# A change to a kernel

A Trainium2 kernel in raw Bass. Each change is traced through the code before it is run; then its result is given, and at the end why.

## The inputs

From the reference program:

~~~python
D_MODEL = 2048
BATCH = 1
SEQ = 256
DEPTH = 1
BLOCK = 128
N_BRANCH = 4
BRANCH_W = D_MODEL // 4
A_HEADS = 4
A_HD = BRANCH_W // (2 * A_HEADS)
B_WIDTH = BRANCH_W
B_BLOCKS = 8
B_CONV = 4
B_C = 8.0
C_HEADS = 4
C_HD = BRANCH_W // C_HEADS
D_HEADS = 8
D_KV = 2
D_GROUP = D_HEADS // D_KV
D_HD = BRANCH_W // D_HEADS
WINDOW = 128
D_FF = -(-8 * D_MODEL // (3 * 256)) * 256
IN_SIZES = (
    2 * A_HEADS * A_HD, 2 * A_HEADS * A_HD, 2 * A_HEADS * A_HD,
    B_WIDTH, B_WIDTH,
    C_HEADS * C_HD, C_HEADS * C_HD, C_HEADS * C_HD, C_HEADS,
    D_HEADS * D_HD, D_KV * D_HD, D_KV * D_HD,
    N_BRANCH * D_MODEL,
)
IN_COLS = sum(IN_SIZES)
RMS_EPS = 1e-6
NEG_INF = -1e30
HEAD_DIM = 128
N_MEM = 256
GRID_W = 64
DIL_PAIRS = ((128, 1), (512, 4), (2048, 16))
A_HEADS_PER_GROUP = 2
A_HEADS_2 = A_HEADS_PER_GROUP * len(DIL_PAIRS)
A_BLOCK = 64
B_Q_HEADS = 6
B_KV_HEADS = 2
B_QBLOCK = 128
ROPE_THETA = 10000.0
N_BRANCH_2 = 3
REL_BUCKETS = 32
REL_MAX_DIST = 1024
def setup_inputs(seed=0):
    out = dict(first_inputs(seed))
    for name, value in second_inputs(seed + 1).items():
        if name != "x":
            out[name + "_2"] = value
    return out
def setup_inputs(seed=0):
    import zlib
    import numpy as np
    out = dict(_drawn_inputs(seed))
    spreads = {}
    factors = {'b_gate': 8.0,
     'diff_lk1': 3.684,
     'diff_lq2': 3.863,
     'diff_subln': 5.655,
     'lru_ba': 8.0,
     'lru_bx': 8.0,
     'swa_sinks': 8.0,
     'norm_ffn': 3.802,
     'g_mix_2': 5.373,
     'g_qa_2': 8.0,
     'g_ka_2': 8.0,
     'g_qb_2': 8.0,
     'g_kb_2': 8.0,
     'g_mem_2': 8.0,
     'g_qc_2': 8.0,
     'g_kc_2': 8.0,
     'g_ffn_2': 8.0}
    for name, (base, spread) in spreads.items():
        noise = np.random.default_rng([zlib.crc32(name.encode()), seed]).standard_normal(out[name].shape)
        drawn = base * np.exp(spread * noise) if base else spread * noise
        out[name] = jnp.asarray(drawn.astype(out[name].dtype))
    for name, factor in factors.items():
        out[name] = (out[name] * factor).astype(out[name].dtype)
    return out
~~~

## The kernel

This version passes the check below. Parts that the changes do not touch are left out, as marked.

~~~python
import math
from contextlib import ExitStack
import numpy as np
import concourse.bass as bass
from concourse import mybir
F32 = mybir.dt.float32
F32R = mybir.dt.float32r
BF16 = mybir.dt.bfloat16
ALU = mybir.AluOpType
ACT = mybir.ActivationFunctionType
AX = mybir.AxisListType.X
P = 128
SEQ = 256
D = 2048
KT = D // P
BW = 512
NB = D // BW
# ... lines 18 to 21 left out
RAW_SLOTS, PART_SLOTS = 3, 4
# ... lines 23 to 26 left out
KB = 1024
class Line:
    def __init__(self, sem):
        self.sem, self.count, self.queue, self.seen = sem, 0, [], {}
    def wait(self, *tickets):
        for sem, value in tickets:
            if self.seen.get(sem.name, 0) < value:
                self.seen[sem.name] = value
                self.queue.append(lambda e, s=sem, v=value: e.wait_ge(s, v))
    def run(self, instruction):
        self.queue.append(instruction)
    def do(self, instruction):
        self.count += 1
        self.queue.append(lambda e: instruction(e).then_inc(self.sem, 1))
        return (self.sem, self.count)
# ... lines 42 to 44 left out
class Slot:
    def __init__(self, view):
        self.view, self._users, self.held = view, [], False
    @property
    def users(self):
        return self._users
    @users.setter
    def users(self, tickets):
        self._users, self.held = tickets, False
# ... lines 54 to 78 left out
def build(nc, dram, out):
    ctx = ExitStack()
    with ctx:
        sem_of = {n: ctx.enter_context(nc.semaphore(f"done_{n}")) for n in ("pe", "act", "dve", "pool")}
        pe, act, dve, pool = (Line(sem_of[n]) for n in ("pe", "act", "dve", "pool"))
        sp = Line(None)
        raw_landed = [ctx.enter_context(nc.semaphore(f"raw_landed{i}")) for i in range(RAW_SLOTS)]
        def load(line, to, of, sem_name=None, count=[0]):
            count[0] += 1
            sem = ctx.enter_context(nc.semaphore(sem_name or f"load{count[0]}"))
            line.run(lambda e: e.dma_start(to, of).then_inc(sem, 16))
            return (sem, 16)
        class Port:
            def __init__(self, line, name):
                self.line, self.n = line, 0
                self.sem = ctx.enter_context(nc.semaphore(name))
            def move(self, to, of):
                if self.n:
                    self.line.wait((self.sem, 16 * self.n))
                self.n += 1
                self.line.run(lambda e: e.dma_start(to, of).then_inc(self.sem, 16))
                return (self.sem, 16 * self.n)
# ... lines 101 to 104 left out
        def place(name, shape, dtype, offset):
            return nc.alloc_sbuf_tensor_at(name, [P, *shape], dtype, offset=offset)
        X_AT, RAW_AT = region(16 * KB), region(RAW_SLOTS * 8 * KB)
        HI_AT, LO_AT = region(PART_SLOTS * 4 * KB), region(PART_SLOTS * 4 * KB)
        U_AT, R_AT, Q_AT = region(32 * KB), region(48 * KB), region(48 * KB)
        resid = place("resid", [2, D], F32, X_AT)
# ... lines 111 to 113 left out
        class Split:
# ... lines 115 to 118 left out
            def wrote(self, tiles, tickets, parts=1):
                for k in tiles:
                    self.ready.setdefault(k, []).append(tickets)
# ... lines 122 to 128 stand in the diff
                return self.parts if k in self.ready else 1
        def small(name, shape, dtype=F32):
            size = int(np.prod(shape)) * (4 if dtype != BF16 else 2)
            return place(name, shape, dtype, region((size + 31) // 32 * 32))
        ident = small("ident", [P])
        diag_mask = small("diag_mask", [P])
        ones = small("ones", [SEQ])
        junk = small("junk", [BW], BF16)
        gains = small("gains", [6, KT])
        lru_cols = small("lru_cols", [8, 4])
        stats = small("stats", [192])
        tab1_at = region(3 * KB)
# ... lines 141 to 147 left out
        onehot4 = small("onehot4", [4])
        sink_rows = small("sink_rows", [8])
# ... lines 150 to 157 stand in the diff
                turn[kind] += 1
            slot = slots[turn[kind] % len(slots)]
            turn[kind] += 1
            pe.wait(*slot.users)
            slot.held = True
            return slot
        def matmul(o, w, x, start=True, stop=True):
            pe.run(lambda e: e.matmul(o, w, x, start=start, stop=stop, skip_group_check=True))
        def matmul_done(o, w, x, start=True, stop=True):
            return pe.do(lambda e: e.matmul(o, w, x, start=start, stop=stop, skip_group_check=True))
# ... lines 168 to 172 left out
        def tt(line, o, a, b, op):
            return line.do(lambda e: e.tensor_tensor(o, a, b, op))
        def ts(line, o, a, s1, op0, s2=None, op1=None):
            if op1 is None:
                return line.do(lambda e: e.tensor_scalar(o, a, s1, None, op0))
            return line.do(lambda e: e.tensor_scalar(o, a, s1, s2, op0, op1))
        def stt(o, a, s, b, op0, op1):
            return dve.do(lambda e: e.scalar_tensor_tensor(o, a, s, b, op0, op1))
        def activate(o, a, func, **kw):
            return act.do(lambda e: e.activation(o, a, func, **kw))
        def scaled(o, a, scale):
            return activate(o, a, ACT.Copy, scale=scale)
# ... lines 185 to 196 left out
        def columns(n):
            used_stats[0] += n
            assert used_stats[0] <= 192
            return stats[:, used_stats[0] - n:used_stats[0]]
        junk_written = []
        def square_sum(a, o, ready=()):
            act.wait(*ready, *junk_written)
            junk_written[:] = [activate(junk[:, 0:a.shape[1]], a, ACT.Square, accum_out=o)]
            return junk_written[0]
        def inverse_root(o, squares, n, ready):
            pool.wait(*ready)
# ... lines 208 to 213 stand in the diff
        fill_ones = pool.do(lambda e: e.memset(ones[:, :], 1.0))
        fill_half = pool.do(lambda e: e.memset(minus_half[:, :], -0.5))
        pool.wait(fill_half)
        one_row = pool.do(lambda e: e.memset(table[32:33, :], 1.0))
        pool.wait(one_row)
# ... lines 219 to 232 left out
        def load_next_chunk():
            c = stream["loaded"]
            if c >= len(chunks):
                return
            name, b, k, n, cols = chunks[c]
            slot = c % RAW_SLOTS
            if c >= RAW_SLOTS:
                sp.wait(*last_split[c - RAW_SLOTS])
            raw_loads[slot] += 1
            raw_ticket[c] = (raw_landed[slot], 16 * raw_loads[slot])
            to, of = raw[:, slot, 0:n * cols], dram[name][b, :, k * cols:(k + n) * cols]
            sp.run(lambda e: e.dma_start(to, of).then_inc(raw_landed[slot], 16))
            stream["loaded"] += 1
        def split_next_half():
# ... lines 247 to 258 left out
            if h + 1 == len(halves) or halves[h + 1][0] != c:
                last_split[c] = [t_hi, t_lo]
                load_next_chunk()
            stream["split"] += 1
# ... lines 263 to 277 stand in the diff
            assert (want, kb) == (name, b), (want, kb, name, b)
            stream["block"] += 1
            slot = take("acc", acc)
            v = slot.view
            for j in range(kn // HALF_KT):
# ... lines 283 to 286 left out
                for i in range(HALF_KT):
                    kt = HALF_KT * j + i
                    first, last = kt == 0, kt == kn - 1
                    pe.wait(*left.tickets(kt))
# ... lines 291 to 316 left out
        def put_tile_block(left, src, j, t, gain, ready):
            bank = take("misc", misc)
            pe.wait(*ready, ident_ready)
            done = turn_tiles(bank.view, [src[:, i * P:(i + 1) * P] for i in range(4)])
            o = slice(t * P, (t + 1) * P)
            if gain is None:
                pieces = [(left.hi[:, 4 * j:4 * j + 4, o], left.lo[:, 4 * j:4 * j + 4, o],
                           bank.view[:, :].rearrange("p (a b) -> p a b", a=4), None)]
            else:
                pieces = [(left.hi[:, k, o], left.lo[:, k, o], bank.view[:, (k - 4 * j) * P:(k - 4 * j + 1) * P],
                           gain[:, k:k + 1]) for k in range(4 * j, 4 * j + 4)]
                act.wait(gains_ready)
                dve.wait(gains_ready)
# ... lines 330 to 340 stand in the diff
                     ("head_gain_cols", head_gain_cols[:, :]), ("fox_bias", fox_bias[0:4, :]),
# ... lines 342 to 360 stand in the diff
        dqT, cqT, ckT = spot("dqT", 12, [4, SEQ]), spot("cqT", 16, [4, SEQ]), spot("ckT", 20, [4, SEQ])
        cv, dkT, cfT = spot("cv", 24, [2, BW]), spot("dkT", 28, [SEQ]), spot("cfT", 29, [SEQ])
        dv = spot("dv", 30, [2, P])
        lxT, lgT = spot("lxT", 32, [4, SEQ]), spot("lgT", 36, [4, SEQ])
        y_lru = Split("y_lru", 4, Q_AT + 24 * KB)
        y_diff = Split("y_diff", 4, Q_AT + 32 * KB)
        y_win = Split("y_win", 4, Q_AT + 40 * KB)
# ... lines 368 to 381 stand in the diff
        got_lg = keep(1, lgT)
        def log1p(o, e, s, s2, ready):
            dve.wait(*ready)
            t = ts(dve, s2, e, 2.0, ALU.add)
# ... lines 386 to 393 left out
            for k in (15, 13, 11, 9, 7, 5, 3):
                dve.wait(t)
                t = stt(o, o, 1.0 / k, s2, ALU.add, ALU.mult)
            dve.wait(t)
            t = stt(o, o, 1.0, s, ALU.add, ALU.mult)
# ... lines 399 to 412 stand in the diff
            soft, e, s, s2 = columns(4), columns(4), columns(4), columns(4)
            neg = columns(4)
            t = ts(dve, neg, lru_cols[:, 7, :], -1.0, ALU.mult)
# ... lines 416 to 488 left out
            dve.wait(root, ix)
# ... lines 490 to 501 left out
            t = stt(work[:, :, :], work[:, :, :], 0.5, lgT[:, :, :], ALU.mult, ALU.mult)
            got = split_store([(y_lru.hi[:, :, :], y_lru.lo[:, :, :], work[:, :, :], None)], [t])
# ... lines 504 to 520 stand in the diff
        SPANS = ((0, P), (P, 3 * P))
        def scores(q, k, more=None, ready=()):
            bank = take("misc", misc)
# ... lines 524 to 536 left out
        def exponents(p, src, neg_max, total, ready):
            act.wait(*ready)
            for qt, (a, b) in enumerate(SPANS):
                t = activate(p[:, a:b], src[:, a:b], ACT.Exp, bias=neg_max[:, qt:qt + 1],
                             accum_out=total[:, qt:qt + 1])
# ... lines 542 to 569 left out
        def diff_attention():
            pool.wait(*y_lru.tickets(0))
# ... lines 572 to 575 left out
            dve.wait(ld["subln_col"])
# ... lines 577 to 579 left out
            for h in range(4):
                slope = 2.0 ** (-8.0 * (h + 1) / 4)
                e_done = []
                for m in range(2):
# ... lines 584 to 587 left out
                    dve.wait(done, ld["c_dist_a"], *p.users, lam_ready)
# ... lines 589 to 628 left out
                c = scaled(y.view[:, :, :], o[:, 0:SEQ].rearrange("p (a b) -> p a b", a=2), 1.0)
                bank.users = [c]
                root = inverse_root(ss, ss, P, [t])
                yield
# ... lines 633 to 638 stand in the diff
                y.users = [done]
                act.wait(gain_ready)
                bank.users = split_store([(y_diff.hi[:, h, :], y_diff.lo[:, h, :], bank.view[:, 0:SEQ], sub_gain)],
# ... lines 642 to 644 left out
        def window_attention():
            neg_sink, es = columns(8), columns(4)
            dve.wait(ld["sinks"])
            ns_ready = ts(dve, neg_sink, sink_rows[:, :], -1.0, ALU.mult)
            for j in range(4):
                pTs = []
                for kv in range(2):
# ... lines 652 to 655 left out
                    nm, total = attn_stats[kv][:, 0:2], attn_stats[kv][:, 2:4]
                    bank, done = scores(dqT[rows, j, :], dkT[rows, :], ready=[*got_dq, got_dk])
                    dve.wait(done, ld["c_dist_d"], *p.users)
# ... lines 659 to 667 left out
                    t = tt(dve, total, total, es[:, 2 * kv:2 * kv + 2], ALU.add)
                    dve.wait(t)
                    t = dve.do(lambda e, total=total: e.reciprocal(total, total))
# ... lines 671 to 676 stand in the diff
                    yield
                bank = take("misc", misc)
                pe.wait(*pTs, got_dv)
# ... lines 680 to 689 left out
        def forget_attention():
# ... lines 691 to 694 left out
            dve.wait(got_cf, ld["fox_bias"], *y_diff.tickets(3), fill_ones, ld["c_onehot4"])
# ... lines 696 to 716 left out
            for h in range(4):
                p, pT = prob[h % 2], probT[h % 2]
                nm, total = attn_stats[h % 2][:, 0:2], attn_stats[h % 2][:, 2:4]
# ... lines 720 to 732 left out
                t = dve.do(lambda e, total=total: e.reciprocal(total, total))
# ... lines 734 to 739 stand in the diff
                bank = take("misc", misc)
                pe.wait(t, *got_cv)
                hs = slice(h * P, (h + 1) * P)
# ... lines 743 to 747 left out
                bank.users = split_store([(y_fox.hi[:, h, :], y_fox.lo[:, h, :], bank.view[:, 0:SEQ], None)], [done])
# ... lines 749 to 763 stand in the diff
                for c in range(NB):
                    gate = gate_slots[(n * NB + c) % 2]
                    bias_ready = read_gate.before(n, c, gate)
                    slot, done = stream_block(f"w_gates{suffix}", n * NB + c, left)
# ... lines 768 to 771 left out
                    cs = slice(c * BW, (c + 1) * BW)
# ... lines 773 to 783 left out
        gate_slots = [Slot(spot(f"gate{i}", 4 * i, [2, BW], Q_AT)) for i in range(2)]
        mixed = spot("mixed", 8, [2, D], Q_AT)
# ... lines 786 to 798 stand in the diff
        def mixed_to_left(left, pending):
            def after(c, m):
                def move():
# ... lines 802 to 808 stand in the diff
            mixed, gate_slots, BiasedGates(), mixed_to_left(merged, None))
        def residual_blocks(name, left, scale, squares, nxt, gain, extra=None):
            got = []
            for j in range(NB):
                slot, done = stream_block(name, j, left)
                cs = slice(j * BW, (j + 1) * BW)
# ... lines 815 to 821 left out
                if squares is not None:
                    act.wait(m)
                    for t in range(2):
                        s = square_sum(resid[:, t, cs], squares[:, NB * t + j:NB * t + j + 1])
                    got.append(s)
                    if nxt is not None:
                        def move(j=j, m=m, cs=cs):
# ... lines 829 to 843 stand in the diff
            for part, blocks in enumerate(FF_PARTS):
                hidden = Split(f"hidden_{down_n}{part}", 4 * FF_PARTS[0], R_AT)
                moves = []
                for j in range(blocks):
# ... lines 848 to 864 left out
                    def move(j=j, m=m, sig=sig, hidden=hidden):
                        for t in range(2):
                            put_tile_block(hidden, sig.view[:, t, :], j, t, None, [m])
                            if t:
# ... lines 869 to 875 stand in the diff
                block += blocks
            return ready
        v_left = Split("v", KT, U_AT)
        squares1 = columns(8)
        ready = residual_blocks("w_out", merged, 0.5, squares1, v_left, gains[:, 1, :])
        silu = [Slot(spot(f"silu{i}", 4 * i, [2, BW], Q_AT)) for i in range(2)]
        def ffn_rows(squares, ready):
            r = columns(2)
            half_r, half_r2 = columns(2), columns(2)
            root = row_root(squares, r, ready)
            dve.wait(root)
# ... lines 887 to 895 left out
        after_mix = merged.tickets(KT - 1)
        def memory_in():
            got = []
            for j in range(NB):
                for t in range(2):
                    b = mem_blocks[(2 * j + t) % 2]
                    pool.wait(*b.users, *after_mix)
                    t_in = mem_port[(2 * j + t) % 2].move(b.view[:, :], dram["mem"][t, :, j * BW:(j + 1) * BW])
                    yield
                    yield
                    act.wait(t_in, *after_mix)
                    s = square_sum(b.view[:, :], mem_squares[:, NB * t + j:NB * t + j + 1])
                    put_tile_block(mem_left, b.view, j, t, gains[:, 5, :], [t_in])
                    b.users = [s, *mem_left.ready[4 * j][-1]]
                    got.append(s)
                    yield
            mem_root.append(row_root(mem_squares, r_mem, got))
        mem_root = []
# ... lines 914 to 929 stand in the diff
        root = row_root(squares2, r1, ready)
        def block_norm():
            got = []
            u2_read = [t for k in range(KT) for t in u2.tickets(k)]
            for j in range(NB):
                row = final_row[j % 2]
                pool.wait(*row.users, *[t for k in range(KT) for t in mem_left.tickets(k)])
                r_in = row_port[j % 2].move(
                    row.view[:, :], dram["norm_final"][0:1, j * BW:(j + 1) * BW].partition_broadcast(P))
                dve.wait(r_in, root, *u2_read)
                act.wait(*u2_read)
                cs = slice(j * BW, (j + 1) * BW)
# ... lines 942 to 947 left out
                got.append(s)
                yield
            back = row_root(squares2, r2, got)
            dve.wait(back)
# ... lines 952 to 958 stand in the diff
        stage_m = [Slot(spot(f"stage_m{i}", 44 + 2 * i, [BW], Q_AT)) for i in range(2)]
# ... lines 960 to 969 stand in the diff
        dve.wait(ld["head_gain_cols"])
        q_gain = columns(4)
        q_gain_ready = ts(dve, q_gain, head_gain_cols[:, :], scale128, ALU.mult)
# ... lines 973 to 976 left out
        def head_norms(stages, heads, staged):
            rotary = heads[0][0] in ("qb", "kb")
            for t in range(2):
                st, ss = stages[t], head_ss[t]
                v4 = st.view[:, :].rearrange("p (a b) -> p a b", a=4)
                act.wait(staged[t], *turned.users)
                sq = activate(turned.view[:, :], st.view[:, :], ACT.Square)
                dve.wait(sq)
# ... lines 985 to 987 left out
                root = inverse_root(ss, ss, P, [s])
                yield
                dve.wait(root)
                s = tt(dve, v4, v4, ss.unsqueeze(2).to_broadcast([P, 4, P]), ALU.mult)
                src = st
                if rotary:
# ... lines 994 to 1008 left out
                    dve.wait(s, *turned.users)
# ... lines 1010 to 1015 left out
                    m2 = tt(dve, rope_work[:, :, :], x1, cos, ALU.mult)
                    dve.wait(m1, m2)
# ... lines 1018 to 1024 stand in the diff
                src.users = [done]
                act.wait(done, q_gain_ready, ld["head_gain_cols"])
# ... lines 1027 to 1039 left out
        def project_heads(name, b, left, row_scale, ready, stages, heads):
            slot, done = stream_block(name, b, left)
            if stages[0] in stage_task:
                finish(stage_task[stages[0]])
            act.wait(*ready, done)
            staged = []
            for t in range(2):
                act.wait(*stages[t].users)
# ... lines 1048 to 1054 stand in the diff
            act.wait(*ready, done)
            got = []
            for to, c0, b0, n in spans:
# ... lines 1058 to 1066 left out
        rr = r12_ready
        qc_task = project_heads("w_in2", 0, u2, r12, rr, stage, [("qc", i) for i in range(4)])
        prob2 = [Slot(spot(f"prob2_{i}", 40 + 2 * i, [2, SEQ])) for i in range(2)]
        prob2T = [Slot(spot(f"prob2T_{i}", 44 + 2 * i, [2, SEQ])) for i in range(2)]
        y_cross = Split("y_cross", 4, Q_AT + 36 * KB)
        y_gqa = Split("y_gqa", 6, Q_AT + 24 * KB)
        y_dil = Split("y_dil", 2, Q_AT + 44 * KB)
        stat2 = [columns(4), columns(4)]
        def dense_attention(n_heads, q, k, v, group, y, ready):
            for h in range(n_heads):
                kv = h // group
                p, pT = prob2[h % 2], prob2T[h % 2]
                nm, total = stat2[h % 2][:, 0:2], stat2[h % 2][:, 2:4]
                bank = take("misc", misc)
                pe.wait(*ready())
                for qt in range(2):
                    t = matmul_done(bank.view[:, qt * SEQ:(qt + 1) * SEQ], q[:, h, qt * P:(qt + 1) * P], k[:, kv, :],
                                    start=qt == 0)
                s = bank.view[:, :].rearrange("p (a b) -> p a b", a=2)
                dve.wait(t)
                t = dve.do(lambda e, nm=nm, s=s: e.tensor_reduce(nm, s, AX, ALU.max, negate=True))
                act.wait(t, *p.users)
                for qt in range(2):
                    t = activate(p.view[:, qt, :], s[:, qt, :], ACT.Exp, bias=nm[:, qt:qt + 1],
                                 accum_out=total[:, qt:qt + 1])
                bank.users = [t]
                yield
                dve.wait(t)
                t = dve.do(lambda e, total=total: e.reciprocal(total, total))
# ... lines 1096 to 1101 stand in the diff
                p.users = [done]
                yield
# ... lines 1104 to 1109 stand in the diff
                    done = matmul_done(bank.view[:, 0:SEQ], v[:, st, kv * P:(kv + 1) * P], pT.view[:, st, :],
                                       st == 0, st == 1)
                pT.users = [done]
                yield
                bank.users = split_store([(y.hi[:, h, :], y.lo[:, h, :], bank.view[:, 0:SEQ], None)], [done])
                y.wrote([h], bank.users)
# ... lines 1116 to 1166 stand in the diff
                hh, qt = divmod(i, 2)
                p = probd[i % 2]
                pool.wait(*p.users, *table_out)
# ... lines 1170 to 1175 left out
            for i in range(4):
# ... lines 1177 to 1180 left out
                nm, total = stat2[i % 2][:, 0:1], stat2[i % 2][:, 2:3]
# ... lines 1182 to 1196 left out
                dve.wait(t)
                t = dve.do(lambda e, total=total: e.reciprocal(total, total))
# ... lines 1199 to 1204 stand in the diff
                    done = turn_tiles(bank.view, [flat[:, (3 * half + n) * P:(3 * half + n + 1) * P] for n in range(3)])
                    act.wait(done, *pT.users)
                    c = scaled(pT.view[:, :, :, :].rearrange("p a b c -> p (a b c)")[:, 384 * half:384 * (half + 1)],
# ... lines 1208 to 1213 left out
                for n in range(6):
                    g, st = divmod(n, 2)
# ... lines 1216 to 1219 left out
                o = slice(qt * P, (qt + 1) * P)
                bank.users = split_store([(y_dil.hi[:, hh, o], y_dil.lo[:, hh, o], bank.view[:, 0:P], None)], [done])
# ... lines 1222 to 1233 stand in the diff
                return [g]
# ... lines 1235 to 1241 stand in the diff
        mix("2", u2, [(y_cross, 4, cross_task), (y_gqa, 6, gqa_task), (y_dil, 2, dil_task)],
            mixed, gate_slots, ScaledGates(), mixed_to_left(merged2, None))
        v2 = Split("v2", KT, U_AT)
        squares3 = columns(8)
        ready = residual_blocks("w_out2", merged2, 0.5, squares3, v2, gains[:, 4, :])
# ... lines 1247 to 1250 left out
        def store(j, m):
            sp.wait(m)
            cs = slice(j * BW, (j + 1) * BW)
# ... lines 1254 to 1260 stand in the diff
        block = ctx.enter_context(nc.Block())
        block.sync(sp.emit)
# ... lines 1263 to 1285 left out
    onehots = np.zeros((3, 33, 512), np.float32)
# ... lines 1287 to 1290 left out
        onehots[g, 32] = np.where(valid, 0.0, MASKED)
# ... lines 1292 to 1308 left out
    aq, ak, av, bx, bg, cq, ck, cv, cf, dq, dk, dv, gz = (w[:, a:b] for a, b in zip(at[:-1], at[1:]))
# ... lines 1310 to 1341 left out
    qa, ka, va, qb, kb, vb, qc, gz = (w[:, x:y] for x, y in zip(at[:-1], at[1:]))
# ... lines 1343 to 1362 left out
    dram = {n: nc.dram_tensor(f"in_{n}", v.shape, mybir.dt.from_np(v.dtype), kind="ExternalInput").ap()
            for n, v in arrays.items()}
    dram["scratch_bias"] = nc.dram_tensor("scratch_bias", (6, P, BW), F32, kind="Internal").ap()
    out = nc.dram_tensor("out_tokens", (2, P, D), F32, kind="ExternalOutput").ap()
    build(nc, dram, out)
    got = run_bass_kernel_spmd(nc, [{f"in_{n}": v for n, v in arrays.items()}], core_ids=[0])
    return got.results[0]["out_tokens"].reshape(1, SEQ, D)
~~~

## The check

Each version is built for the chip and then run in the instruction-level simulator with its race detector on. The run must end, and the outputs must be finite and agree with the reference within bounds. A version can fail by a data race, a semaphore race, a deadlock, NaN or inf, wrong values, a read of memory that it has not written, or a refusal by the build. The simulator fills memory that was never written with NaN and refuses most reads of bytes that still belong to an earlier tile. The race detector takes semaphore waits and drains, with what follows from them, as order. Queue order serves between TensorE's matmuls and transposes, except in the row-tile case below; on another engine it does not order a compute instruction's write after an earlier compute instruction's read, whatever the distance. It also counts as data races, when nothing orders them, two engines on one PSUM bank and 32-partition quadrant, reads included; two matmuls from different row tiles of one tiling mode into one bank and quadrant; and two Pool instructions in which different Q7 cores both read or both write the same 16 partitions, the cores being counted from each operand's start partition. A wait on an engine's compute instruction covers its earlier compute instructions. Most reads of SBUF or PSUM bytes last written under another tensor's name are refused, padding included.

## Change 1, to the kernel above

~~~diff
--- before.py
+++ after.py
@@ -122,7 +122,7 @@
                     self.parts = parts
             def tickets(self, k):
                 while len(self.ready.get(k, ())) < self.parts_of(k):
-                    assert background, "a left operand that nobody writes"
+                    assert movers or tasks, "a left operand that nobody writes"
                     step_background()
                 return [t for group in self.ready[k] for t in group]
             def parts_of(self, k):
@@ -150,8 +150,8 @@
         table = small("table", [6])
         minus_half = small("minus_half", [16])
         assert at[0] <= nc.sbuf_usable_end, (at[0], nc.sbuf_usable_end)
-        acc = [Slot(ctx.enter_context(nc.psum_tensor(f"acc{i}", [P, 2, BW], F32))) for i in range(3)]
-        misc = [Slot(ctx.enter_context(nc.psum_tensor(f"misc{i}", [P, BW], F32))) for i in range(2)]
+        acc = [Slot(ctx.enter_context(nc.psum_tensor(f"acc{i}", [P, 2, BW], F32))) for i in range(2)]
+        misc = [Slot(ctx.enter_context(nc.psum_tensor(f"misc{i}", [P, BW], F32))) for i in range(4)]
         turn = {"acc": 0, "misc": 0}
         def take(kind, slots):
             while slots[turn[kind] % len(slots)].held:
@@ -208,6 +208,11 @@
             t = ts(pool, o, squares, 1.0 / n, ALU.mult, EPS, ALU.add)
             pool.wait(t)
             return tt(pool, o, o, minus_half[:, 0:o.shape[1]], ALU.pow)
+        def row_root(squares, o, ready):
+            total = columns(2)
+            dve.wait(*ready)
+            t = dve.do(lambda e: e.tensor_reduce(total, squares.rearrange("p (t j) -> p t j", j=NB), AX, ALU.add))
+            return inverse_root(o, total, D, [t])
         const_ready = [load(pool, t[:, :] if len(t.shape) == 2 else t[:, :, :], dram[n], f"ld_{n}")
                        for t, n in ((ident, "c_ident"), (gains, "gains"))]
         ident_ready, gains_ready = const_ready
@@ -263,15 +268,16 @@
         def split_ahead(h):
             while stream["split"] < min(h + AHEAD + 1, len(halves)):
                 split_next_half()
-        background = []
+        movers, tasks = [], []
         def step_background():
-            if background:
-                try:
-                    next(background[0])
-                except StopIteration:
-                    background.pop(0)
+            for lane in (movers, tasks):
+                if lane and not lane[0].gi_running:
+                    try:
+                        next(lane[0])
+                    except StopIteration:
+                        lane.pop(0)
         def finish(task):
-            while task in background:
+            while task in movers or task in tasks:
                 step_background()
         def stream_block(name, b, left, feature_major=0):
             want, kb, k0, kn, cols = plan[stream["block"]]
@@ -330,11 +336,13 @@
             bank.users = split_store(pieces, [done])
             left.wrote(range(4 * j, 4 * j + 4), bank.users, parts=2)
         lhs = Split("u", KT, U_AT)
-        x_ready = []
-        for t in range(2):
-            x_ready.append(load(sp, resid[:, t, :], dram["x"][t], f"ld_x{t}"))
-        for _ in range(RAW_SLOTS):
-            load_next_chunk()
+        x_ready = {}
+        for j in range(NB):
+            for t in range(2):
+                cs = slice(j * BW, (j + 1) * BW)
+                x_ready[t, j] = load(sp, resid[:, t, cs], dram["x"][t, :, cs], f"ld_x{t}_{j}")
+            if j < RAW_SLOTS:
+                load_next_chunk()
         ld = {}
         for n, v in (("c_diag_mask", diag_mask[:, :]), ("c_dist_a", dist_a[:, :]), ("c_dist_d", dist_d[:, :]),
                      ("lru_cols", lru_cols[:, :, :]), ("subln_col", subln_col[:, :]),
@@ -342,19 +350,34 @@
                      ("c_onehot4", onehot4[0:4, :]), ("table", table[0:32, :])):
             ld[n] = load(pool, v, dram[n], f"ld_{n}")
         ld["sinks"] = load(pool, sink_rows[:, :], dram["sinks"].partition_broadcast(P), "ld_sinks")
-        scaled_x = place("scaled_x", [2, D], F32, Q_AT)
-        squares = columns(2)
-        r_mix = columns(2)
-        for t in range(2):
-            act.wait(x_ready[t])
-            big_junk = place(f"big_junk{t}", [D], F32, R_AT + t * 8 * KB)
-            sq = activate(big_junk[:, :], resid[:, t, :], ACT.Square, accum_out=squares[:, t:t + 1])
-            root = inverse_root(r_mix[:, t:t + 1], squares[:, t:t + 1], D, [sq])
-            for j in range(NB):
-                dve.wait(root, x_ready[t])
-                cs = slice(j * BW, (j + 1) * BW)
-                m = ts(dve, scaled_x[:, t, cs], resid[:, t, cs], r_mix[:, t:t + 1], ALU.mult)
-                put_tile_block(lhs, scaled_x[:, t, cs], j, t, gains[:, 0, :], [m])
+        squares0, r_mix = columns(8), columns(2)
+        diag_r = place("diag_r", [2, P], F32, Q_AT)
+        r_rows = place("r_rows", [SEQ], F32, Q_AT + KB)
+        def first_rows():
+            got = [square_sum(resid[:, t, j * BW:(j + 1) * BW], squares0[:, NB * t + j:NB * t + j + 1], [x_ready[t, j]])
+                   for j in range(NB) for t in range(2)]
+            yield
+            root = row_root(squares0, r_mix, got)
+            dve.wait(root, ident_ready)
+            for t in range(2):
+                m = ts(dve, diag_r[:, t, :], ident[:, :], r_mix[:, t:t + 1], ALU.mult)
+            yield
+            bank = take("misc", misc)
+            pe.wait(m, fill_ones)
+            for t in range(2):
+                done = matmul_done(bank.view[:, t * P:(t + 1) * P], ones[:, 0:P], diag_r[:, t, :], start=t == 0)
+            act.wait(done)
+            bank.users = [scaled(r_rows[:, :], bank.view[:, 0:SEQ], 1.0)]
+            r_ready0.extend([root, *bank.users])
+        r_ready0 = []
+        for j in range(NB):
+            def move(j=j):
+                for t in range(2):
+                    put_tile_block(lhs, resid[:, t, j * BW:(j + 1) * BW], j, t, gains[:, 0, :], [x_ready[t, j]])
+                yield
+            movers.append(move())
+        rows_task = first_rows()
+        movers.append(rows_task)
         def spot(name, kb, shape, base=R_AT, dtype=F32):
             return place(name, shape, dtype, base + int(kb * KB))
         aqT, akT, av = spot("aqT", 0, [4, SEQ]), spot("akT", 4, [4, SEQ]), spot("av", 8, [2, BW])
@@ -368,14 +391,16 @@
         y_fox = Split("y_fox", 4, R_AT + 40 * KB)
         def keep(b, to, feature_major=True, scale=1.0):
             slot, done = stream_block("w_in", b, lhs, feature_major=4 if feature_major else 0)
-            act.wait(done)
+            finish(rows_task)
             got = []
             for i in range(2):
-                o = to[:, 2 * i:2 * i + 2, :] if feature_major else to[:, i, :]
-                a = slot.view[:, i, :]
                 if feature_major:
-                    a = a.rearrange("p (a b) -> p a b", a=2)
-                got.append(scaled(o, a, scale))
+                    dve.wait(done, *r_ready0)
+                    got.append(stt(to[:, 2 * i:2 * i + 2, :], slot.view[:, i, :].rearrange("p (a b) -> p a b", a=2),
+                                   scale, r_rows[:, :].unsqueeze(1).to_broadcast([P, 2, SEQ]), ALU.mult, ALU.mult))
+                else:
+                    act.wait(done, *r_ready0)
+                    got.append(scaled(to[:, i, :], slot.view[:, i, :], r_mix[:, i:i + 1]))
             slot.users = got
             return got
         got_lx = keep(0, lxT)
@@ -399,14 +424,13 @@
             dve.wait(t)
             return ts(dve, o, o, 2.0, ALU.mult)
         def lru():
-            xc, gate_w = spot("xc", 0, [4, SEQ], Q_AT), spot("lru_gate_w", 4, [8, P], Q_AT)
+            xc, gate_w = spot("xc", 0, [4, SEQ], Q_AT + 24 * KB), spot("lru_gate_w", 4, [8, P], Q_AT)
             decay, drive = spot("decay", 8, [4, SEQ], Q_AT), spot("drive", 12, [4, SEQ], Q_AT)
             work = spot("lru_work", 16, [4, SEQ], Q_AT)
             work2 = spot("lru_work2", 20, [4, SEQ], Q_AT)
-            pool.wait(*lhs.tickets(KT - 1))
             w_ready = load(pool, gate_w[:, :, :], dram["lru_gate_w"], "ld_lru_gate_w")
             cols_ready = ld["lru_cols"]
-            dve.wait(*got_lx, *got_lg, cols_ready, *lhs.tickets(KT - 1))
+            dve.wait(*got_lx, *got_lg, cols_ready)
             act.wait(*got_lx, cols_ready)
             half_bias = columns(8)
             hb = [ts(dve, half_bias[:, 4 * g:4 * g + 4], lru_cols[:, 5 + g, :], 0.5, ALU.mult) for g in range(2)]
@@ -504,17 +528,18 @@
             y_lru.wrote(range(4), got)
             yield
         lru_task = lru()
-        background.append(lru_task)
+        tasks.append(lru_task)
         got_aq = keep(2, aqT, scale=64 ** -0.5)
         got_ak = keep(3, akT)
         got_av = keep(4, av, feature_major=False)
         slot, done = stream_block("w_in_misc", 0, lhs, feature_major=2)
-        act.wait(done)
-        got_dk = scaled(dkT[:, :], slot.view[:, 0, 0:SEQ], 1.0)
-        got_cf = scaled(cfT[:, :], slot.view[:, 0, SEQ:2 * SEQ], 1.0)
-        got_dv = scaled(dv[:, :, :], slot.view[:, 1, 0:SEQ].rearrange("p (a b) -> p a b", a=2), 1.0)
-        slot.users = [got_dv]
-        finish(lru_task)
+        dve.wait(done, *r_ready0)
+        act.wait(done, *r_ready0)
+        got_dk = tt(dve, dkT[:, :], slot.view[:, 0, 0:SEQ], r_rows[:, :], ALU.mult)
+        got_cf = tt(dve, cfT[:, :], slot.view[:, 0, SEQ:2 * SEQ], r_rows[:, :], ALU.mult)
+        for t in range(2):
+            got_dv = scaled(dv[:, t, :], slot.view[:, 1, t * P:(t + 1) * P], r_mix[:, t:t + 1])
+        slot.users = [got_cf, got_dv]
         prob = [Slot(spot(f"prob{i}", 32 + 1.5 * i, [384])) for i in range(2)]
         probT = [Slot(spot(f"probT{i}", 35 + 1.5 * i, [384])) for i in range(2)]
         y_tok = [Slot(spot(f"y_tok{i}", 38 + i, [2, P])) for i in range(2)]
@@ -633,6 +658,7 @@
                 dve.wait(root, c)
                 for qt in range(2):
                     pools = t = ts(dve, y.view[:, qt, :], y.view[:, qt, :], ss[:, qt:qt + 1], ALU.mult)
+                yield
                 bank = take("misc", misc)
                 pe.wait(t)
                 done = turn_tiles(bank.view, [y.view[:, 0, :], y.view[:, 1, :]])
@@ -671,6 +697,7 @@
                     dve.wait(t)
                     for qt, (a, b) in enumerate(SPANS):
                         t = ts(dve, p.view[:, a:b], p.view[:, a:b], total[:, qt:qt + 1], ALU.mult)
+                    yield
                     t, read = turn_probs(p.view, pT, [t])
                     p.users = [read]
                     pTs.append(t)
@@ -734,6 +761,7 @@
                 dve.wait(t)
                 for qt, (a, b) in enumerate(SPANS):
                     t = ts(dve, p.view[:, a:b], p.view[:, a:b], total[:, qt:qt + 1], ALU.mult)
+                yield
                 t, read = turn_probs(p.view, pT, [t])
                 p.users = [read]
                 yield
@@ -749,15 +777,15 @@
                 y_fox.wrote([h], bank.users)
                 yield
         diff_task = diff_attention()
-        background.append(diff_task)
+        tasks.append(diff_task)
         got_dq = keep(5, dqT, scale=64 ** -0.5)
         win_task = window_attention()
-        background.append(win_task)
+        tasks.append(win_task)
         got_cq = keep(6, cqT, scale=128 ** -0.5)
         got_ck = keep(7, ckT)
         got_cv = keep(8, cv, feature_major=False)
         fox_task = forget_attention()
-        background.append(fox_task)
+        tasks.append(fox_task)
         def mix(suffix, left, branches, mixed, gate_slots, read_gate, after):
             last = {}
             for n, (y, tiles, task) in enumerate(branches):
@@ -786,13 +814,14 @@
         bias_port = Port(pool, "bias_landed")
         class BiasedGates:
             def before(self, n, c, gate):
-                pool.wait(*gate.users, *y_lru.tickets(0))
+                pool.wait(*gate.users, *y_lru.tickets(0), *got_ck, got_cf)
                 row = dram["b_gate"][0:1, (n * NB + c) * BW:(n * NB + c + 1) * BW]
                 return bias_port.move(gate.view[:, 0, :], row.partition_broadcast(P))
             def evacuate(self, slot, done, gate, bias_ready):
                 dve.wait(done, bias_ready)
                 for t in (1, 0):
-                    s = tt(dve, gate.view[:, t, :], slot.view[:, t, :], gate.view[:, 0, :], ALU.add)
+                    s = stt(gate.view[:, t, :], slot.view[:, t, :], r_mix[:, t:t + 1], gate.view[:, 0, :],
+                            ALU.mult, ALU.add)
                 slot.users = [s]
                 act.wait(s)
                 return [activate(gate.view[:, :, :], gate.view[:, :, :], ACT.Tanh, scale=0.5)]
@@ -802,7 +831,7 @@
                     for t in range(2):
                         put_tile_block(left, mixed[:, t, c * BW:(c + 1) * BW], c, t, None, [m])
                         yield
-                background.append(move())
+                movers.append(move())
             return after
         merged = Split("m", KT, R_AT)
         mix("", lhs, [(y_lru, 4, lru_task), (y_diff, 4, diff_task), (y_win, 4, win_task), (y_fox, 4, fox_task)],
@@ -829,15 +858,10 @@
                             for t in range(2):
                                 put_tile_block(nxt, resid[:, t, cs], j, t, gain, [m])
                                 yield
-                        background.append(move())
+                        movers.append(move())
                 if extra:
                     extra(j, m)
             return got
-        def row_root(squares, o, ready):
-            total = columns(2)
-            dve.wait(*ready)
-            t = dve.do(lambda e: e.tensor_reduce(total, squares.rearrange("p (t j) -> p t j", j=NB), AX, ALU.add))
-            return inverse_root(o, total, D, [t])
         def ffn(names, left, half_r, half_r2, r_ready, squares, nxt, gain, extra=None):
             gate_n, up_n, down_n = names
             block = 0
@@ -869,7 +893,7 @@
                                 sig.users = hidden.ready[4 * j][-1]
                             yield
                     moves.append(move())
-                    background.insert(0, moves[-1])
+                    movers.append(moves[-1])
                 last = part == len(FF_PARTS) - 1
                 ready = residual_blocks(down_n, hidden, 1.0, squares if last else None,
                                         nxt, gain, extra if last else None)
@@ -914,16 +938,41 @@
         gain12 = columns(16)
         dve.wait(gains_ready)
         gain12_ready = tt(dve, gain12, gains[:, 2, :], gains[:, 3, :], ALU.mult)
-        mem_task = memory_in()
+        toeplitz = dram["scratch_bias"]
+        onehots, rows_out = spot("onehots", 44, [BW], Q_AT), spot("bias_rows", 46, [BW], Q_AT)
+        spread = place("table_spread", [6, P], F32, tab1_at)
+        onehot_port, store_port = Port(pool, "onehots_landed"), Port(pool, "bias_rows_stored")
+        table_out, spread_read = [], []
+        def bias_table():
+            dve.wait(one_row, ld["table"], *y_diff.tickets(3), *y_win.tickets(3))
+            wide = dve.do(lambda e: e.tensor_copy(spread[0:33, :, :],
+                                                  table[0:33, :].unsqueeze(2).to_broadcast([33, 6, P])))
+            done = None
+            for h in range(6):
+                if h % 2 == 0:
+                    pool.wait(*([done] if done else after_mix))
+                    t = onehot_port.move(onehots[0:33, :], dram["c_onehots"][h // 2])
+                    yield
+                    yield
+                bank = take("misc", misc)
+                pe.wait(t, wide)
+                done = matmul_done(bank.view[:, :], spread[0:33, h, :], onehots[0:33, :])
+                act.wait(done, *after_mix, *table_out[-1:])
+                c = scaled(rows_out[:, :], bank.view[:, :], 1.0)
+                bank.users = [c]
+                pool.wait(c)
+                table_out.append(store_port.move(toeplitz[h], rows_out[:, :]))
+                yield
+                yield
+            spread_read.append(done)
+        mem_task, table_task = memory_in(), bias_table()
         u2 = Split("u2", KT, U_AT)
         act.wait(gain12_ready)
         squares2 = columns(8)
-        background.append(mem_task)
+        tasks.extend([mem_task, table_task])
         ready = ffn(("w_ffn_gate", "w_ffn_up", "w_ffn_down"), v_left, half_r, half_r2, r_ready,
                     squares2, u2, gain12)
-        finish(mem_task)
-        while background:
-            step_background()
+        finish(table_task)
         r1, r2, r12 = columns(2), columns(2), columns(2)
         final_row = [Slot(spot(f"final_row{i}", 40 + 2 * i, [BW], Q_AT)) for i in range(2)]
         row_port = [Port(pool, f"final_row_landed{i}") for i in range(2)]
@@ -952,7 +1001,7 @@
             r12_ready.append(tt(dve, r12, r1, r2, ALU.mult))
         r12_ready = []
         norm_task = block_norm()
-        background.append(norm_task)
+        movers.append(norm_task)
         qaT, kaT, va = spot("qaT", 0, [6, SEQ]), spot("kaT", 6, [6, SEQ]), spot("va", 12, [2, 6 * P])
         qbT, kbT, vb = spot("qbT", 18, [6, SEQ]), spot("kbT", 24, [2, SEQ]), spot("vb", 26, [2, 2 * P])
         qcT, kcT, vc = spot("qcT", 28, [4, SEQ]), spot("kcT", 32, [4, SEQ]), spot("vc", 36, [2, BW])
@@ -960,10 +1009,12 @@
         stage = [Slot(spot(f"stage{i}", 2 * i, [BW], Q_AT)) for i in range(2)]
         turned = Slot(spot("turned", 4, [BW], Q_AT))
         rope_work = spot("rope_work", 6, [4, 64], Q_AT)
-        pool.wait(*y_diff.tickets(3), *y_win.tickets(3))
+        pool.wait(*spread_read)
         tab_ready = [load(pool, rope[:, :, :, :], dram["c_rope"], "ld_rope"),
                      load(pool, head_gain_rows[:, :, :].rearrange("p a b -> p (a b)"),
                           dram["head_gain_rows"].partition_broadcast(P), "ld_head_gain_rows")]
+        for st in stage_m:
+            st.users = [table_out[-1], *spread_read]
         head_ss = [columns(4), columns(4)]
         gain_col = {}
         scale128 = 128 ** -0.5
@@ -1018,7 +1069,7 @@
                     s = tt(dve, outs[:, :, :, 1], outs[:, :, :, 1], rope_work[:, :, :], ALU.add)
                     st.users = [s]
                     src = turned
-                    yield
+                yield
                 bank = take("misc", misc)
                 pe.wait(s)
                 done = turn_tiles(bank.view, [src.view[:, i * P:(i + 1) * P] for i in range(4)])
@@ -1048,7 +1099,7 @@
                 staged.append(scaled(stages[t].view[:, :], slot.view[:, t, :], row_scale[:, t:t + 1]))
             slot.users = staged
             task = stage_task[stages[0]] = head_norms(stages, heads, staged)
-            background.insert(0, task)
+            movers.append(task)
             return task
         def project_values(name, b, left, row_scale, ready, spans):
             slot, done = stream_block(name, b, left)
@@ -1096,6 +1147,7 @@
                 dve.wait(t)
                 for qt in range(2):
                     t = ts(dve, p.view[:, qt, :], p.view[:, qt, :], total[:, qt:qt + 1], ALU.mult)
+                yield
                 bank = take("misc", misc)
                 pe.wait(t)
                 done = turn_tiles(bank.view, [p.view[:, qt, st * P:(st + 1) * P] for st in range(2) for qt in range(2)])
@@ -1104,6 +1156,7 @@
                 act.wait(done, *pT.users)
                 t = scaled(pT.view[:, :, :], bank.view[:, :].rearrange("p (a b) -> p a b", a=2), 1.0)
                 bank.users = [t]
+                yield
                 bank = take("misc", misc)
                 pe.wait(t)
                 for st in range(2):
@@ -1116,51 +1169,23 @@
                 yield
         cross_task = dense_attention(4, qcT, kcT, vc, 1, y_cross,
                                      lambda: [*head_ready["qc"], *head_ready["kc"], *got_vc])
-        background.append(cross_task)
+        tasks.append(cross_task)
         project_heads("w_in2", 1, u2, r12, rr, stage, [("qb", j) for j in range(4)])
         project_heads("w_in2", 2, u2, r12, rr, stage, [("qb", 4), ("qb", 5), ("kb", 0), ("kb", 1)])
         got_vb = project_values("w_in2", 3, u2, r12, rr, [(vb, 0, 0, 2 * P), (va, 0, 2 * P, 2 * P)])
         gqa_task = dense_attention(6, qbT, kbT, vb, 3, y_gqa,
                                    lambda: [*head_ready["qb"], *head_ready["kb"], *got_vb])
-        background.append(gqa_task)
+        tasks.append(gqa_task)
         got_va = got_vb + project_values("w_in2", 4, u2, r12, rr, [(va, 2 * P, 0, BW)])
         heads_a = [("qa", i) for i in range(6)] + [("ka", i) for i in range(6)]
         for g in range(3):
             a_task = project_heads("w_in2", 5 + g, u2, r12, rr, stage, heads_a[4 * g:4 * g + 4])
-        finish(a_task)
-        toeplitz = dram["scratch_bias"]
-        onehots = spot("onehots", 0, [BW], Q_AT)
-        rows_out = spot("bias_rows", 2, [BW], Q_AT)
-        spread = spot("table_spread", 4, [6, P], Q_AT)
-        def bias_table():
-            users = [*stage[0].users, *stage[1].users, *turned.users]
-            dve.wait(one_row, ld["table"], *users)
-            wide = dve.do(lambda e: e.tensor_copy(spread[0:33, :, :],
-                                                  table[0:33, :].unsqueeze(2).to_broadcast([33, 6, P])))
-            stores, done = [], wide
-            for h in range(6):
-                if h % 2 == 0:
-                    pool.wait(*users, done)
-                    t = onehot_port.move(onehots[0:33, :], dram["c_onehots"][h // 2])
-                bank = take("misc", misc)
-                pe.wait(t, wide)
-                done = matmul_done(bank.view[:, :], spread[0:33, h, :], onehots[0:33, :])
-                act.wait(done, *users, *stores)
-                c = scaled(rows_out[:, :], bank.view[:, :], 1.0)
-                bank.users = [c]
-                pool.wait(c)
-                stores = [store_port.move(toeplitz[h], rows_out[:, :])]
-                yield
-            table_out.extend(stores)
-        onehot_port, store_port = Port(pool, "onehots_landed"), Port(pool, "bias_rows_stored")
-        table_out = []
-        table_task = bias_table()
-        background.append(table_task)
-        finish(table_task)
         probd = [Slot(spot(f"probd{i}", 28 + 3 * i, [3, SEQ])) for i in range(2)]
         probdT = [Slot(spot(f"probdT{i}", 34 + 3 * i, [3, 2, P])) for i in range(2)]
         skew_port = [Port(pool, f"bias_landed{i}") for i in range(2)]
         def dilated_attention():
+            while a_task in movers:
+                yield
             pool.wait(*y_cross.tickets(3))
             bias_in = {}
             def fetch(i):
@@ -1199,6 +1224,7 @@
                 dve.wait(t)
                 t = ts(dve, flat, flat, total, ALU.mult)
                 yield
+                yield
                 for half in range(2):
                     bank = take("misc", misc)
                     pe.wait(t)
@@ -1222,12 +1248,13 @@
                 y_dil.wrote([hh], bank.users, parts=2)
                 yield
         dil_task = dilated_attention()
-        background.append(dil_task)
+        tasks.append(dil_task)
         class ScaledGates:
             def before(self, n, c, gate):
                 return None
             def evacuate(self, slot, done, gate, _):
-                act.wait(done, *gate.users, half_r12_ready, *gates_free)
+                finish(a_task)
+                act.wait(done, *gate.users, half_r12_ready, *[u for s in (*stage, turned) for u in s.users])
                 for t in range(2):
                     g = activate(gate.view[:, t, :], slot.view[:, t, :], ACT.Tanh, scale=half_r12[:, t:t + 1])
                 slot.users = [g]
@@ -1235,7 +1262,6 @@
         half_r12 = columns(2)
         dve.wait(*r12_ready)
         half_r12_ready = ts(dve, half_r12, r12, 0.5, ALU.mult)
-        gates_free = [*table_out]
         for g in gate_slots:
             g.users = []
         merged2 = Split("m2", KT, R_AT)
@@ -1254,7 +1280,7 @@
             for t in range(2):
                 stored.append(load(sp, out[t, :, cs], resid[:, t, cs], f"stored{j}_{t}"))
         ffn(("w_ffn_gate2", "w_ffn_up2", "w_ffn_down2"), v2, half_r, half_r2, r_ready, None, None, None, store)
-        while background:
+        while movers or tasks:
             step_background()
         assert stream["half"] == len(halves)
         sp.wait(*stored)
~~~

### Trace

1. Hunks in order.
   - `tickets` asserts on `movers or tasks`.
   - PSUM: `acc` 3 to 2 slots, `misc` 2 to 4.
   - `row_root` moves up.
   - `background` becomes two lanes, and `step_background` advances the head of each.
   - x loads in eight pieces (`ld_x{t}_{j}`), with three chunk loads between them.
   - `scaled_x` and `big_junk` go. `lhs` takes raw `resid` times gain, and `first_rows` makes `r_mix`, `diag_r` and `r_rows` (the last two at Q_AT, 0 to 2 KB).
   - `keep` and the misc block apply r at evacuation.
   - `lru`: `xc` goes to Q_AT+24 KB and two waits go. `finish(lru_task)` goes.
   - Extra yields in the attentions.
   - `BiasedGates` gets new waits and a multiply.
   - Movers are appended, not inserted at 0.
   - `bias_table` moves beside the first FFN, with `spread` at `tab1_at` and rows at Q_AT+44 and 46 KB.
   - `tab_ready` and `stage_m` wait for it.
   - `dilated_attention` yields while `a_task in movers`.
   - `ScaledGates` finishes `a_task` and waits on stage users.

2. PSUM. `[P, 2, BW]` F32 is two 2 KiB banks. 2×2 + 4×1 = 8 banks, and before 3×2 + 2 = 8. The PSUM page of the Trainium skill gives 8, so it fits. Can `take` spin with every slot held? Only a lane's head runs, and a task such as `dense_attention` holds one misc bank across a yield. Even two held of four would close it. The printed blocks set `slot.users` before the next `take("acc")`; the FFN's pair is left out, but gate plus up needs at most two.

3. Prologue. Does `lhs` have its writers? `movers` holds four moves and then `rows_task`. `keep(0)` calls `left.tickets(0)`, which steps move j=0, and that emits both t before its yield. `x_ready[t, j]` is waited on by PE in `put_tile_block` and by ACT in `square_sum`. Interleaved chunk loads: j = 0, 1, 2 give three, which equals `RAW_SLOTS`.

4. `first_rows`. DVE writes `diag_r` after `root, ident_ready`. PE waits `m, fill_ones`. The out-columns 0:128 use start=True, 128:256 start=False. By the skill's `has_written` rule, start clears the bank's bits, so the second overwrites. The result is r[n] in every partition. ACT copies it to `r_rows`. `r_ready0` is filled before `keep` waits, because `finish(rows_task)` precedes it. Closed.

5. `keep`. `stt` has one PSUM input and one SBUF input broadcast along a middle dim, which is legal. In the misc block DVE reads `view[:, 0]` and ACT reads `view[:, 1]`. Each is a whole bank, so no bank is shared. `slot.users = [got_cf, got_dv]` covers both engines.

6. Reuse of Q_AT 0 to 2 KB. `gate0` is loaded after `pool.wait(*gate.users, *y_lru.tickets(0), *got_ck, got_cf)`. The last feature-major reader of `r_rows` is block 7, `got_ck`, and a DVE ticket covers earlier DVE work. `diag_r`'s PE read precedes `r_rows`. Closed.

7. `lru`. `xc` at 24 to 28 KB lies under `y_lru`. The `y_lru` store follows `t`, which comes from the final product, after the gates and `ix` that use `xc`. `gate_w` at 4 to 8 KB has no earlier owner now that `scaled_x` is gone, so the dropped pool wait guards nothing. `prob` overlaps `lxT`, but `diff_task` stands behind `lru_task` in `tasks`, and it opens with `pool.wait(*y_lru.tickets(0))`. The remaining waits there are left out and unchanged.

8. `bias_table`. `spread` is 6×128×4 = 3072 bytes, the size of the `tab1_at` region. DVE waits `y_diff.tickets(3)` and `y_win.tickets(3)` first. Trip h=0: pool waits `after_mix`, loads onehots, PE waits `t, wide`. h=2: the reload waits `done` of h=1. h=5: ACT waits `table_out[-1:]`, the h=4 store. `spread_read` holds the last `done`, and `finish(table_task)` runs before `tab_ready` uses it. `stage_m` gets `[table_out[-1], *spread_read]`. Where `mem_blocks` lies is left out. `mem_task` is ahead in the same lane, so `finish(table_task)` also finishes it.

9. `stats` grows by 8 of 192 columns. The total cannot be formed.

10. `block_norm` calls `u2.tickets(k)` from inside a mover. The u2 moves stand ahead of it in FIFO order, so they are complete by then. `gi_running` prevents re-entry.

11. The split lanes against the tasks that read heads. Before, `project_heads` did `background.insert(0, task)` and `cross_task` was appended to the same list, so only `background[0]` ran and all of `qc`'s head norms came before `dense_attention`. Now the head norms go to `movers` and `tasks.append(cross_task)` goes to the other lane. Does anything hold `cross_task` back until `qc_task` ends?
   - `qc_task = project_heads(...)` is followed by slot definitions, the body of `dense_attention` and the append. No `finish(qc_task)` stands there.
   - `dense_attention` opens with `bank = take("misc", misc)` and `pe.wait(*ready())`. It has no counterpart of `while a_task in movers: yield`.
   - `tasks` is otherwise empty: mem and table are finished, so `cross_task` is its head.

12. By hand, the next `step_background`, reached at the latest in `project_heads("w_in2", 1, ...)` through `finish(stage_task[stages[0]])`, or sooner in `stream_block`:
   - Lane 1: `next(movers[0])`. Even if that is the qc task, it runs t=0 only to the `yield` after `inverse_root(ss, ss, P, [s])`. No transpose and no copy into `qcT` is emitted.
   - Lane 2: `next(cross_task)`. `ready()` evaluates `[*head_ready["qc"], *head_ready["kc"], *got_vc]`. The tickets for writes of `qcT` do not exist yet, since those instructions are emitted later in that generator. `matmul_done(..., q[:, h, qt * P:(qt + 1) * P], k[:, kv, :], ...)` is queued at once.

   The lines that fill `head_ready` are left out, but a ticket from `Line.do` exists only once its instruction is queued.

13. What the chip does. PE's queue holds the score matmuls of head 0 ahead of the transposes that feed `qcT`. The copies into `qcT` wait on `done` of those transposes, so they come after the score read on every schedule. `qcT` is R_AT+28 to 32 KB. Region R last held `hidden` of the first FFN, or nothing. The matmul reads bytes under the name `qcT` that were never written as `qcT`. A race report is less apt: the later write waits on a later PE instruction, which covers the earlier read.

14. Other places. `gqa_task` has the same gap but stands behind `cross_task`. `dilated_attention` is guarded by its `a_task` loop. `ScaledGates.evacuate` finishes `a_task` before it waits on `u for s in (*stage, turned)`, which covers Q_AT 0 to 8 KB.

15. Weighing. Steps 2 to 10 close or rest on unchanged unseen lines. Steps 11 to 13 give a fault on every schedule: the first cross-attention scores are issued before the `qc` heads are written. If the unseen `head_ready` had no key yet, the build itself would stop, which is the lesser possibility. The forecast is a refused read of `qcT` bytes that still belong to another tensor.

Verdict before the run: it reads memory that it has not written, or goes out of bounds (chance of passing: 10 in 100).

### Result

The version read memory that it had not written, or went out of bounds.

~~~text
RuntimeError: Attempt to read data for sbuf tensor qcT_140 (id: 97) accessed memory that's potentially conflicting with
  - hidden_w_ffn_down1_lo_131 (line 106, 
~~~

## Trying a fix

Steps 11 to 13 found this fault. The refused read is of `qcT_140` (id 97), on bytes last written under the name `hidden_w_ffn_down1_lo_131`, and the message is cut after `(line 106,`. Both `dense_attention` tasks must stay back until their head writers have left `movers`, including `gqa_task` from step 14.

~~~diff
--- before.py
+++ after.py
@@ -1124,5 +1124,7 @@
         y_dil = Split("y_dil", 2, Q_AT + 44 * KB)
         stat2 = [columns(4), columns(4)]
-        def dense_attention(n_heads, q, k, v, group, y, ready):
+        def dense_attention(n_heads, q, k, v, group, y, ready, heads_task):
+            while heads_task in movers:
+                yield
             for h in range(n_heads):
                 kv = h // group
@@ -1169,11 +1171,11 @@
                 yield
         cross_task = dense_attention(4, qcT, kcT, vc, 1, y_cross,
-                                     lambda: [*head_ready["qc"], *head_ready["kc"], *got_vc])
+                                     lambda: [*head_ready["qc"], *head_ready["kc"], *got_vc], qc_task)
         tasks.append(cross_task)
         project_heads("w_in2", 1, u2, r12, rr, stage, [("qb", j) for j in range(4)])
-        project_heads("w_in2", 2, u2, r12, rr, stage, [("qb", 4), ("qb", 5), ("kb", 0), ("kb", 1)])
+        b_task = project_heads("w_in2", 2, u2, r12, rr, stage, [("qb", 4), ("qb", 5), ("kb", 0), ("kb", 1)])
         got_vb = project_values("w_in2", 3, u2, r12, rr, [(vb, 0, 0, 2 * P), (va, 0, 2 * P, 2 * P)])
         gqa_task = dense_attention(6, qbT, kbT, vb, 3, y_gqa,
-                                   lambda: [*head_ready["qb"], *head_ready["kb"], *got_vb])
+                                   lambda: [*head_ready["qb"], *head_ready["kb"], *got_vb], b_task)
         tasks.append(gqa_task)
         got_va = got_vb + project_values("w_in2", 4, u2, r12, rr, [(va, 2 * P, 0, BW)])
~~~

`movers` is first in, first out, so once `qc_task` or `b_task` has left it, every earlier head norm has been emitted and `ready()` returns complete tickets. The guard only yields, while `step_background` keeps advancing the other lane, so it should not spin forever. No memory, bank or column is added. The risk is a second fault in the moved table work or in the region reuse of the later attentions, which the early stop hid. Chance of passing: 66 in 100.

The patched version passed the check.

The run confirms the cause for `qc_task` and `cross_task`; the patched version was not run on a chip. The patch cures the fault: both guards hold back only emission, and the two lanes stay. It gives up the early start of `cross_task`. The `b_task` guard was not tested alone, so its need is not proven by a run. That `ready()` is complete for `kc` rests on left-out lines.

## Why change 1 failed

The deciding rule comes from the code: a ticket from `do` exists only once its instruction is queued, so a list of waits built earlier leaves out the writes that are still to be emitted. Before the change, `background.insert(0, task)` put the head norms in front of the attention in a single list.

A chip would be harmed too (not run): the code puts the matmul ahead of the writes, so the scores would use stale FFN data.

The trace in hindsight. The forecast was right, and steps 11 to 13 decided it. The result settles what step 13 left open between "`hidden` of the first FFN, or nothing": it was the first FFN's `hidden`. It also settles step 15's lesser doubt, since the build got past `head_ready` and the simulator refused the read. Step 14's gap at `gqa_task` was not reached by the failing run; the patched version guards it with `b_task`. Steps 2, 7 and 8 rested in part on left-out lines (the FFN's pair of `acc` slots, the remaining `lru` waits, the place of `mem_blocks`), and step 9 left the total of `stats` columns open. The patched version passed with all of these as they stand.

To carry over. When one queue of generators that emit instructions is split into lanes stepped together, check for every consumer that the producer's instructions are already emitted when the consumer collects its tickets, because a wait list built too early silently omits writes not yet queued.
